# A change to a kernel

A Trainium2 kernel in Tile for eight cores. Each change is traced through the code before it is run; then its result is given, and at the end why.

## The inputs

From the reference program:

~~~python
D_MODEL = 2048
BATCH = 1
SEQ = 256
DEPTH = 1
HEAD_DIM = 128
N_HEADS = D_MODEL // HEAD_DIM
N_HEADS_SB = N_HEADS // 2
N_HEADS_DIL = N_HEADS - N_HEADS_SB
D_SB = N_HEADS_SB * HEAD_DIM
D_DIL = N_HEADS_DIL * HEAD_DIM
QKV_WIDTH = 3 * (D_SB + D_DIL)
DILATED_BRANCHES = ((128, 1), (512, 4), (2048, 16))
QUERY_BLOCK = 128
D_FF = 5504
CONV_WIDTH = 3
ROPE_THETA = 10000.0
RMS_EPS = 1e-6
kernel_name = 'hybrid_stickbreaking_dilated_convffn_layer'
_drawn_inputs = setup_float32
def setup_float32(seed: int = 0) -> dict:
    key = jax.random.key(0)
    ks = jax.random.split(key, 16)
    f32 = jnp.float32
    def gain(k, n):
        return 1.0 + 0.05 * jax.random.normal(k, (DEPTH, n), f32)
    return {
        'x': jax.random.normal(ks[0], (BATCH, SEQ, D_MODEL), f32),
        'pre_mix_gain': gain(ks[1], D_MODEL),
        'post_mix_gain': gain(ks[2], D_MODEL),
        'pre_ffn_gain': gain(ks[3], D_MODEL),
        'post_ffn_gain': gain(ks[4], D_MODEL),
        'w_in': jax.random.normal(ks[5], (DEPTH, D_MODEL, QKV_WIDTH), f32) * D_MODEL ** -0.5,
        'sb_out_gain': gain(ks[6], D_SB),
        'dil_out_gain': gain(ks[7], D_DIL),
        'w_out': jax.random.normal(ks[8], (DEPTH, D_SB + D_DIL, D_MODEL), f32) * (D_SB + D_DIL) ** -0.5,
        'w_up': jax.random.normal(ks[9], (DEPTH, D_MODEL, 2 * D_FF), f32) * D_MODEL ** -0.5,
        'conv_w': jax.random.normal(ks[10], (DEPTH, CONV_WIDTH, 2 * D_FF), f32) * CONV_WIDTH ** -0.5,
        'conv_b': 0.02 * jax.random.normal(ks[11], (DEPTH, 2 * D_FF), f32),
        'w_down': jax.random.normal(ks[12], (DEPTH, D_FF, D_MODEL), f32) * D_FF ** -0.5,
    }
def setup_float32(seed=0):
    import zlib
    import numpy as np
    out = dict(_drawn_inputs(seed))
    spreads = {}
    factors = {'conv_b': 3.435}
    for name, (base, spread) in spreads.items():
        noise = np.random.default_rng([zlib.crc32(name.encode()), seed]).standard_normal(out[name].shape)
        drawn = base * np.exp(spread * noise) if base else spread * noise
        out[name] = __import__('jax').numpy.asarray(drawn.astype(out[name].dtype))
    for name, factor in factors.items():
        out[name] = (out[name] * factor).astype(out[name].dtype)
    return out
def setup_inputs():
    return {k: jnp.asarray(v).astype(jnp.bfloat16) for k, v in setup_float32(0).items()}
~~~

## The kernel

This version passes the check below.

~~~python
import math
import numpy as np
import concourse.bass as bass
from concourse import mybir
BF = mybir.dt.bfloat16
F32 = mybir.dt.float32
I32 = mybir.dt.int32
ACT = mybir.ActivationFunctionType
ALU = mybir.AluOpType
AX = mybir.AxisListType
D = 2048
FF = 5504
FL = FF // 8
EPS = 1e-6
NEG = -1e30
CORES = ("core_a", "core_b", "hbm")
def input_shard_spec():
    return {
        "w_out": (None, None, CORES),
        "w_down": (None, None, CORES),
    }
def _bf16(a):
    import ml_dtypes
    return np.asarray(a, dtype=np.float32).astype(ml_dtypes.bfloat16)
def _constants():
    i = np.arange(128)
    kk, qq = i[:, None], i[None, :]
    def dil_count(d):
        ok = d >= 0
        return (ok & (d <= 128)).astype(int) + (ok & (d % 4 == 0)) + (ok & (d % 16 == 0))
    hi = np.zeros((2, 128, 2, 128), np.float32)
    lo = np.zeros((2, 128, 2, 128), np.float32)
    for b, d in enumerate([qq + 128 - kk, qq - kk]):
        hi[0, :, b] = np.where(d > 0, 0.0, NEG)
        c = dil_count(d)
        lg = np.where(c > 0, np.log(np.maximum(c, 1)), NEG).astype(np.float32)
        h = _bf16(lg).astype(np.float32)
        hi[1, :, b] = h
        lo[1, :, b] = np.where(c > 0, lg - h, 0.0)
    tri = np.where(kk >= qq, -1.0, 0.0)
    ones = np.ones((128, 1), np.float32)
    inv = 10000.0 ** (-np.arange(0, 128, 2, dtype=np.float32) / np.float32(128))
    ang = np.arange(256, dtype=np.float32)[None, :] * inv.astype(np.float32)[:, None]
    cos = np.concatenate([np.cos(ang), np.cos(ang)], 0)
    sin = np.concatenate([np.sin(ang), np.sin(ang)], 0)
    rot = np.zeros((128, 128), np.float32)
    for d in range(64):
        rot[d + 64, d] = -1.0
        rot[d, d + 64] = 1.0
    s = 128.0 ** -0.25
    per = []
    for t in range(2):
        sb, dl = float(t == 0), float(t == 1)
        per.append(np.concatenate([
            (cos if t else np.ones_like(cos)) * s, (sin if t else np.zeros_like(sin)) * s, rot, ones * sb, ones * dl,
            hi[t].reshape(128, 256), lo[t].reshape(128, 256), tri * sb,
        ], 1))
    per = np.stack([per[r // 4] for r in range(8)])
    return _bf16(per), _bf16(np.eye(128))
def kernel(tc, ins, outs):
    nc = tc.nc
    out = outs[0]
    per_np, eye_np = _constants()
    per_d = nc.inline_tensor(per_np, name="per_core_tables")
    eye_d = nc.inline_tensor(eye_np, name="eye_table")
    WP = per_np.shape[2]
    sp, dve, act, pe, pool = nc.sync, nc.vector, nc.scalar, nc.tensor, nc.gpsimd
    from contextlib import ExitStack
    with ExitStack() as st:
        sb = st.enter_context(tc.sbuf_pool(name="sb", bufs=1))
        ps = st.enter_context(tc.psum_pool(name="ps", bufs=1))
        def T(shape, dt, name, tag=None):
            return sb.tile(shape, dt, name=name, **({"tag": tag} if tag else {}))
        def PS(shape, dt, name, bank):
            return ps.tile(shape, dt, name=name, tag=f"bank{bank}")
        HV = range(2)
        og = [T([128, 8, 256], BF, f"og{h}") for h in HV]
        mg = [T([128, 8, 256], BF, f"mg{h}") for h in HV]
        sg1 = [T([8, 128], F32, f"sga{h}") for h in HV]
        sg2 = [T([8, 256], F32, f"sgb{h}") for h in HV]
        yg = [[T([128, 8, 256], BF, f"yg{h}{p}") for p in range(3)] for h in HV]
        fg = [T([128, 8, 256], BF, f"fg{h}") for h in HV]
        tg = [T([128, 8, 1], F32, f"tg{h}") for h in HV]
        shared_bufs = og + mg + sg1 + sg2 + yg[0] + yg[1] + fg + tg
        cc = st.enter_context(tc.collective(
            replica_groups=[list(range(8))], shared_outs=[b[:] for b in shared_bufs], sems=len(shared_bufs) + 2))
        sems = iter(cc.sems)
        def gather(buf, mine, rows=False):
            s = next(sems)
            inc = cc.remote_dma_broadcast_einops(buf[:], mine, remote_sem=s,
                                                 repeat="R p f -> S (R p) f" if rows else "R p f -> S p R f")
            trigger = cc.last_trigger
            cc.wait_inc(s, inc, acquire=[buf[:]])
            return trigger
        act.preload_act_table_set("natural_log_exp_and_others")
        eye = T([128, 128], BF, "eye")
        rowsA = T([40, 128], BF, "rowsA")
        act.dma_start(out=rowsA[0:16, :], in_=ins["pre_mix_gain"].rearrange("o (k p) -> (o k) p", p=128))
        act.dma_start(out=eye[:], in_=eye_d[:, :])
        act.dma_start(out=rowsA[16:32, :], in_=ins["pre_ffn_gain"].rearrange("o (k p) -> (o k) p", p=128))
        x = ins["x"][0]
        xs = T([128, 2, 2048], BF, "xs", tag="xs")
        for c in range(4):
            sp.dma_start(out=xs[:, :, c * 512:(c + 1) * 512], in_=x.rearrange("(h p) c -> p h c", p=128)[:, :, c * 512:(c + 1) * 512])
        pid = sp.partition_id()
        c256 = pid * 256
        w_in = ins["w_in"][0].rearrange("(k p) c -> p k c", p=128)
        woff = (pid % 4) * 256 + (pid // 4) * 3072
        hoff = (pid % 4) * 256
        win = [T([128, 4, 3, 256], BF, f"win{k}", tag=f"w{k}") for k in range(4)]
        def load_win(kc, g):
            return sp.dma_start(out=win[kc][:, :, g, :], in_=w_in[:, kc * 4:kc * 4 + 4, bass.ds(woff + g * 1024, 256)])
        tab = T([128, WP], BF, "tab")
        per_r = per_d[bass.ds(pid, 1), :, :].rearrange("o p w -> (o p) w")
        for kc in range(4):
            for g in range(2):
                load_win(kc, g)
        sp.dma_start(out=tab[:, 0:642], in_=per_r[:, 0:642])
        load_win(0, 2)
        sp.dma_start(out=tab[:, 642:], in_=per_r[:, 642:])
        bulk = [load_win(kc, 2) for kc in range(1, 4)]
        for row, name, off in ((32, "post_mix_gain", c256), (34, "pre_ffn_gain", c256), (36, "sb_out_gain", hoff), (38, "dil_out_gain", hoff)):
            sp.dma_start(out=rowsA[row:row + 2, :], in_=ins[name][:, bass.ds(off, 256)].rearrange("o (k p) -> (o k) p", p=128))
        xo = T([128, 2, 256], BF, "xo")
        bulk.append(sp.dma_start(out=xo[:], in_=x.rearrange("(h p) c -> p h c", p=128)[:, :, bass.ds(c256, 256)]))
        DEPTH = 4
        def sync_after(i, j, why):
            tc.add_manual_dep(i.ins, j.ins.name, mybir.DependencyInfo(mybir.DependencyClass.Sync, mybir.DependencyReason.DATA), reason=why)
        def paced(**kw):
            i = sp.dma_start(**kw)
            if len(bulk) >= DEPTH:
                sync_after(i, bulk[-DEPTH], "pace bulk loads")
            bulk.append(i)
            return i
        wo = T([128, 16, 256], BF, "wo", tag="xs")
        w_o = ins["w_out"][0].rearrange("(k p) c -> p k c", p=128)
        for i in range(4):
            paced(out=wo[:, i * 4:i * 4 + 4], in_=w_o[:, i * 4:i * 4 + 4])
        g3b = T([128, 256], BF, "g3b")
        sp.dma_start(out=g3b[:], in_=ins["post_ffn_gain"][:, bass.ds(c256, 256)].to_broadcast([128, 256]))
        rowsB = T([8, FL], BF, "rowsB")
        cw, cb = ins["conv_w"][0], ins["conv_b"]
        fo = pid * FL
        for g in range(2):
            o = fo + g * FF
            sp.dma_start(out=rowsB[g * 4:g * 4 + 3, :], in_=cw[:, bass.ds(o, FL)])
            sp.dma_start(out=rowsB[g * 4 + 3:g * 4 + 4, :], in_=cb[:, bass.ds(o, FL)])
        w_up = ins["w_up"][0].rearrange("(k p) c -> p k c", p=128)
        wuA = [T([128, 8, 752], BF, f"wuA{i}") for i in range(2)]
        wuB = [T([128, 8, 624], BF, f"wuB{i}") for i in range(2)]
        w_up_loads = []
        for grp in (((wuA, 0, 0, 0, 320), (wuB, 0, 1, 0, 256)), ((wuB, 256, 0, 320, 688),), ((wuA, 320, 1, 256, 688),)):
            for i in range(2):
                for dst, o, g, a, b in grp:
                    for k0 in range(0, 8, 2):
                        w_up_loads.append(paced(out=dst[i][:, k0:k0 + 2, o:o + b - a], in_=w_up[:, i * 8 + k0:i * 8 + k0 + 2, bass.ds(fo + g * FF + a, b - a)]))
        wdt = [T([128, 12, 256], BF, f"wd{i}", tag=f"w{i}") for i in range(4)]
        w_dn = ins["w_down"][0].rearrange("(r f) c -> f r c", r=8)
        tiles = [(0, 128), (128, 256), (320, 448), (448, 576), (576, 688), (256, 320)]
        for j in range(6):
            a, b = tiles[j]
            for r in range(0, 8, 4):
                i, e = divmod(j * 8 + r, 12)
                paced(out=wdt[i][0:b - a, e:e + 4, :], in_=w_dn[a:b, r:r + 4])
        def wup(k, g, j):
            a, b = tiles[j]
            if j == 5:
                return wuA[k // 8][:, k % 8, 256:384]
            if g == 0:
                return wuA[k // 8][:, k % 8, a:b] if b <= 320 else wuB[k // 8][:, k % 8, a - 64:b - 64]
            return wuB[k // 8][:, k % 8, a:b] if b <= 256 else wuA[k // 8][:, k % 8, a + 64:b + 64]
        cosT, sinT, rotm, flags = tab[:, 0:256], tab[:, 256:512], tab[:, 512:640], tab[:, 640:642]
        m_hi, m_lo, tri = tab[:, 642:898], tab[:, 898:1154], tab[:, 1154:1282]
        E = mybir.EngineType
        st.enter_context(tc.manual_schedule(engines={E.PE, E.DVE, E.Activation, E.Pool}))
        warm = T([128, 512], BF, "warm")
        dve.memset(warm[:], 0.0)
        eyef = T([128, 128], F32, "eyef")
        ones256 = T([128, 256], BF, "ones256")
        pool.memset(ones256[:], 1.0)
        epsc = T([128, 1], F32, "epsc")
        pool.memset(epsc[:], EPS)
        onesm = T([128, 128], BF, "onesm")
        pool.memset(onesm[:], 1.0 / 128.0)
        ones8 = T([8, 128], F32, "ones8")
        pool.memset(ones8[:], 1.0)
        usA = [T([128, 2, 130], F32, f"usA{j}") for j in range(6)]
        for j in range(6):
            pool.memset(usA[j][:, :, 0:2], 0.0)
        ys = [[T([128, 2, 128], BF, f"ys{h}{p}") for p in range(3)] for h in HV]
        for h in HV:
            pool.memset(ys[h][2][:], 0.0)
        pool.tensor_copy(eyef[:], eye[:])
        def keep_warm(n, bank):
            w = PS([128, 512], F32, "wps", bank)
            for _ in range(n):
                pe.matmul(w[:], lhsT=warm[:, 0:128], rhs=warm[:], start=True, stop=True)
        keep_warm(6, 3)
        gA = T([128, 40], F32, "gA")
        pt = PS([128, 32], BF, "ptA", 2)
        pe.transpose(pt[:], rowsA[0:32, :], eye[0:32, 0:32])
        dve.tensor_copy(gA[:, 0:32], pt[:])
        keep_warm(1, 3)
        hT = T([128, 16, 256], BF, "hT", tag="hT")
        x2T = T([128, 16, 256], BF, "x2T", tag="x2T")
        sxp = T([128, 2, 4], F32, "sxp")
        junk = T([128, 512], BF, "junk")
        qk = [PS([128, 4, 128], F32, f"qk{h}", h) for h in HV]
        ptx = []
        def x2_chunk(q):
            for kk in range(4):
                k = q * 4 + kk
                act.activation(x2T[:, k, :], ptx[q][:, kk, :], ACT.Copy, scale=gA[:, 16 + k:17 + k])
        for q in range(4):
            ptx.append(PS([128, 4, 256], BF, f"ptx{q}", 4 + q))
            for h in HV:
                for kk in range(4):
                    k = q * 4 + kk
                    pe.transpose(ptx[q][:, kk, h * 128:(h + 1) * 128], xs[:, h, k * 128:(k + 1) * 128], eye[:])
            for h in HV:
                act.activation(junk[:], xs[:, h, q * 512:(q + 1) * 512], ACT.Square, accum_out=sxp[:, h, q:q + 1])
            for kk in range(4):
                k = q * 4 + kk
                dve.tensor_scalar(out=hT[:, k, :], in0=ptx[q][:, kk, :], scalar1=gA[:, k:k + 1], scalar2=None, op0=ALU.mult)
            if q == 1:
                x2_chunk(0)
        for q in range(1, 4):
            x2_chunk(q)
        def qk_mm(h, ks):
            for k in ks:
                for n in range(4):
                    i, g = divmod(n, 2)
                    pe.matmul(qk[h][:, n, :], lhsT=win[k // 4][:, k % 4, g, i * 128:(i + 1) * 128], rhs=hT[:, k, h * 128:(h + 1) * 128],
                              start=(k == 0 and n == 0), stop=(k == 15 and n == 3))
        def v_mm(h, ks):
            for k in ks:
                pe.matmul(vp[h][:], lhsT=hT[:, k, h * 128:(h + 1) * 128], rhs=win[k // 4][:, k % 4, 2, :],
                          start=(k == 0), stop=(k == 15))
        sx = T([128, 2], F32, "sx")
        dve.reduce_sum(out=sx[:], in_=sxp[:], axis=AX.X)
        def rsqrt_mean(dst, src, tmp):
            act.activation(tmp, src, ACT.Ln, scale=1.0 / D, bias=epsc[:])
            return act.activation(dst, tmp, ACT.Exp, scale=-0.5)
        sxb = T([128, 256], F32, "sxb")
        r0b = T([128, 256], BF, "r0b")
        cosr = T([128, 256], BF, "cosr")
        sinr = T([128, 256], BF, "sinr")
        f32t = T([128, 256], F32, "f32t")
        keep_warm(2, 3)
        qk_mm(0, range(0, 4))
        qk_mm(1, range(0, 4))
        spx = PS([128, 256], F32, "spx", 3)
        for h in HV:
            pe.matmul(spx[:, h * 128:(h + 1) * 128], lhsT=sx[:, h:h + 1].to_broadcast([128, 128]), rhs=eyef[:], start=True, stop=True)
        rsqrt_mean(r0b[:], spx[:], f32t[:])
        act.activation(sxb[:], spx[:], ACT.Copy)
        r0 = T([128, 2], F32, "r0")
        r0t = T([128, 2], F32, "r0t")
        rsqrt_mean(r0[:], sx[:], r0t[:])
        qk_mm(0, range(4, 8))
        qk_mm(0, range(8, 12))
        qk_mm(1, range(4, 6))
        qk_mm(0, range(12, 16))
        def each(name, shape, dt, tag=None):
            return [T(shape, dt, f"{name}{h}", tag=tag and f"{tag}{h}") for h in HV]
        q0, t1, t2 = each("q0_", [128, 4, 128], BF, "gl"), each("t1_", [128, 4, 128], BF, "ta"), each("t2_", [128, 4, 128], BF, "tb")
        qr = [T([128, 4, 128], BF, f"qr{h}") for h in HV]
        za, spl, P = ([T([128, 2, 1 + h, 128], dt, f"{n}{h}", tag=f"{n}{h}") for h in HV] for n, dt in (("za", F32), ("spl", BF), ("P", BF)))
        mx, dg, sq = each("mx", [128, 2], F32), each("dgm", [128, 2, 128], BF), each("sq", [128, 2, 2, 128], BF)
        d2, oT, vs = each("d2_", [128, 2, 128], F32), each("oT", [128, 2, 128], BF), each("vs", [128, 256], BF)
        TS = [slice(h * 128, (h + 1) * 128) for h in HV]
        isf = T([128, 2], F32, "isf")
        nall, ndil, dones, sones = (T([128, 128], BF, n) for n in ("nall", "ndil", "dones", "sones"))
        def bc(ap, n, at=1):
            shape = list(ap.shape)
            shape.insert(at, n)
            return ap.unsqueeze(at).to_broadcast(shape)
        def rope_a(h):
            act.activation(q0[h][:], qk[h][:], ACT.Copy)
            dve.tensor_tensor(out=t1[h][:], in0=q0[h][:], in1=bc(cosr[:, TS[h]], 4), op=ALU.mult)
        def rope_b(h, bank):
            rp = PS([128, 4, 128], F32, f"rp{h}", bank)
            pe.matmul(rp[:], lhsT=rotm, rhs=q0[h][:], start=True, stop=True)
            dve.tensor_tensor(out=t2[h][:], in0=rp[:], in1=bc(sinr[:, TS[h]], 4), op=ALU.mult)
            dve.tensor_tensor(out=qr[h][:], in0=t1[h][:], in1=t2[h][:], op=ALU.add)
        def scores(name, h, last, bank):
            t = PS([128, 2, 1 + h, 128], F32, f"{name}{h}", bank)
            a = 0 if h else 128
            for n, m in enumerate((m_hi, m_lo)):
                pe.matmul(t[:].rearrange("p i b q -> p i (b q)"), lhsT=eye[:], rhs=bc(m[:, a:256], 2), start=(n == 0), stop=False)
            for i in HV:
                for b in range(1 + h):
                    pe.matmul(t[:, i, b, :], lhsT=qr[b][:, 2 * i + 1, :], rhs=qr[h][:, 2 * i, :], start=False, stop=(last and i == 1 and b == h))
            return t
        def sp_a(h, z):
            dve.tensor_scalar(out=za[h][:].bitcast(I32), in0=z[:].bitcast(I32), scalar1=0x7fffffff, scalar2=None, op0=ALU.bitwise_and)
            act.activation(za[h][:], za[h][:], ACT.Exp, scale=-1.0)
            act.activation(za[h][:], za[h][:], ACT.Ln, bias=1.0)
        def sp_b(h, z):
            dve.scalar_tensor_tensor(out=spl[h][:], in0=z[:], scalar=0.0, in1=za[h][:], op0=ALU.max, op1=ALU.add)
        def row_max(h, bank):
            t = PS([128, 2, 128 * (1 + h)], F32, f"zq{h}", bank)
            for b in range(1 + h):
                m = m_hi[:, 0:128] if b < h else m_hi[:, 128:256]
                pe.matmul(t[:, :, b * 128:(b + 1) * 128], lhsT=m, rhs=bc(eye[:], 2), start=(b == 0), stop=False)
            for i in HV:
                for b in range(1 + h):
                    pe.matmul(t[:, i, b * 128:(b + 1) * 128], lhsT=qr[h][:, 2 * i, :], rhs=qr[b][:, 2 * i + 1, :], start=False, stop=(i == 1 and b == h))
            return t
        def max_dg(h, t):
            dve.reduce_max(out=mx[h][:], in_=t[:], axis=AX.X)
            for i in HV:
                dve.tensor_scalar(out=dg[h][:, i, :], in0=eye[:], scalar1=mx[h][:, i:i + 1], scalar2=None, op0=ALU.mult)
        def probs(h, z2):
            pe.matmul(z2[:], lhsT=ndil[:], rhs=bc(dg[h][:], 1 + h, 2), start=False, stop=False)
            if h:
                pe.matmul(z2[:, :, 0, :], lhsT=nall[:], rhs=spl[h][:, :, 1, :], start=False, stop=False)
            pe.matmul(z2[:], lhsT=tri, rhs=spl[h][:], start=False, stop=True)
            act.activation(P[h][:], z2[:], ACT.Exp)
        def heads_a(h, bank):
            n = PS([128, 2, 2, 128], F32, f"nd{h}", bank)
            for i in HV:
                for b in range(1 + h):
                    pe.matmul(n[:, 0, i, :], lhsT=vs[b][:, i * 128:(i + 1) * 128], rhs=P[h][:, i, b, :], start=(b == 0), stop=(b == h))
            pe.matmul(n[:, 1], lhsT=sones[:], rhs=ones256[:], start=True, stop=False)
            for b in range(1 + h):
                pe.matmul(n[:, 1], lhsT=dones[:], rhs=P[h][:, :, b, :], start=False, stop=(b == h))
            act.activation(sq[h][:, 0], n[:, 0], ACT.Square)
            act.activation(sq[h][:, 1], n[:, 1], ACT.Square, scale=math.sqrt(EPS))
            return n
        def heads_b(h, n, bank):
            ss = PS([128, 2, 128], F32, f"ss{h}", bank)
            for a in range(2):
                pe.matmul(ss[:], lhsT=onesm[:], rhs=sq[h][:, a], start=(a == 0), stop=(a == 1))
            act.activation(d2[h][:], ss[:], ACT.Ln)
            act.activation(d2[h][:], d2[h][:], ACT.Exp, scale=-0.5)
        def heads_c(h, n):
            for i in HV:
                dve.scalar_tensor_tensor(out=oT[h][:, i, :], in0=n[:, 0, i, :], scalar=hg[:, i:i + 1], in1=d2[h][:, i, :], op0=ALU.mult, op1=ALU.mult)
            return gather(og[h], oT[h][:].rearrange("p i t -> p (i t)"))
        dve.tensor_tensor(out=cosr[:], in0=r0b[:], in1=cosT, op=ALU.mult)
        dve.tensor_tensor(out=sinr[:], in0=r0b[:], in1=sinT, op=ALU.mult)
        pool.tensor_copy(isf[:], flags)
        for t, src, col, m in ((nall, ones256, 0, -1.0), (ndil, ones256, 1, -1.0), (dones, ones256, 1, 1.0), (sones, onesm, 0, 1.0)):
            pool.tensor_scalar(out=t[:], in0=src[:, 0:128], scalar1=isf[:, col:col + 1], scalar2=m, op0=ALU.mult, op1=ALU.mult)
        rope_a(0)
        qk_mm(1, range(6, 8))
        rope_b(0, 4)
        vp = [PS([128, 256], F32, "vp0", 2)]
        v_mm(0, range(0, 8))
        zA = scores("z", 0, True, 5)
        sp_a(0, zA)
        zqA = row_max(0, 6)
        max_dg(0, zqA)
        sp_b(0, zA)
        yA = scores("y", 0, False, 7)
        v_mm(0, range(8, 16))
        act.activation(vs[0][:], vp[0][:], ACT.Copy, scale=r0[:, 0:1])
        probs(0, yA)
        hg = T([128, 2], F32, "hg")
        gg = T([128, 2], F32, "gg")
        ptb = PS([128, 8], BF, "ptb", 3)
        pe.transpose(ptb[:], rowsA[32:40, :], eye[32:40, 32:40])
        dve.tensor_copy(gA[:, 32:40], ptb[:])
        dve.tensor_scalar(out=hg[:], in0=gA[:, 36:38], scalar1=isf[:, 0:1], scalar2=None, op0=ALU.mult)
        dve.scalar_tensor_tensor(out=hg[:], in0=gA[:, 38:40], scalar=isf[:, 1:2], in1=hg[:], op0=ALU.mult, op1=ALU.add)
        dve.tensor_tensor(out=gg[:], in0=gA[:, 32:34], in1=gA[:, 34:36], op=ALU.mult)
        qk_mm(1, range(8, 10))
        nA = heads_a(0, 0)
        qk_mm(1, range(10, 12))
        heads_b(0, nA, 4)
        ogA = heads_c(0, nA)
        qk_mm(1, range(12, 16))
        rope_a(1)
        vp.append(PS([128, 256], F32, "vp1", 3))
        v_mm(1, range(0, 8))
        rope_b(1, 5)
        v_mm(1, range(8, 16))
        act.activation(vs[1][:], vp[1][:], ACT.Copy, scale=r0[:, 1:2])
        zB = scores("z", 1, True, 6)
        sp_a(1, zB)
        zqB = row_max(1, 4)
        max_dg(1, zqB)
        xoT = T([128, 2, 256], BF, "xoT")
        pxo = PS([128, 2, 256], BF, "pxo", 5)
        for c in range(2):
            for h in HV:
                pe.transpose(pxo[:, c, TS[h]], xo[:, h, c * 128:(c + 1) * 128], eye[:])
        act.activation(xoT[:], pxo[:], ACT.Copy)
        ms, sqm, mraw, m1 = (each(n, [128, 2, 128], BF) for n in ("ms", "sqm", "mraw", "m1"))
        prod = each("prod", [128, 2, 2, 128], BF)
        st1, st2r = each("st1", [1, 128], F32), each("st2r", [1, 256], F32)
        def out_proj(h, c, bank):
            mp = PS([128, 128], F32, f"mp{h}{c}", bank)
            for i in range(2):
                for r in range(8):
                    pe.matmul(mp[:], lhsT=wo[:, 2 * r + i, c * 128:(c + 1) * 128], rhs=og[h][:, r, TS[i]],
                              start=(i == 0 and r == 0), stop=(i == 1 and r == 7))
            act.activation(sqm[h][:, c], mp[:], ACT.Square)
            dve.tensor_scalar(out=ms[h][:, c], in0=mp[:], scalar1=gg[:, c:c + 1], scalar2=None, op0=ALU.mult)
            act.activation(mraw[h][:, c], mp[:], ACT.Copy)
        def mix_send(h, bank):
            s1 = PS([1, 128], F32, f"s1_{h}", bank)
            for c in range(2):
                pe.matmul(s1[:], lhsT=ones256[:, 0:1], rhs=sqm[h][:, c], start=(c == 0), stop=(c == 1))
            dve.tensor_copy(st1[h][:], s1[:])
            gather(sg1[h], st1[h][:], rows=True)
            return gather(mg[h], ms[h][:].rearrange("p c t -> p (c t)"))
        def cross_a(h):
            for c in range(2):
                dve.tensor_scalar(out=m1[h][:, c], in0=mraw[h][:, c], scalar1=gA[:, 32 + c:33 + c], scalar2=None, op0=ALU.mult)
            dve.tensor_tensor(out=prod[h][:, :, 0], in0=m1[h][:], in1=xoT[:, :, TS[h]], op=ALU.mult)
            dve.tensor_tensor(out=prod[h][:, :, 1], in0=m1[h][:], in1=m1[h][:], op=ALU.mult)
        def cross_b(h, bank):
            s2 = PS([1, 256], F32, f"s2_{h}", bank)
            for c in range(2):
                pe.matmul(s2[:], lhsT=ones256[:, 0:1], rhs=prod[h][:, c], start=(c == 0), stop=(c == 1))
            dve.tensor_copy(st2r[h][:], s2[:])
            gather(sg2[h], st2r[h][:], rows=True)
        r1w = each("r1w", [128, 128], BF)
        r1f, tq, r2s = (each(n, [128, 128], F32) for n in ("r1f", "tq", "r2s"))
        r1t, r2t = (each(n, [128, 128], F32, "rt") for n in ("r1t", "r2t"))
        x1T = T([128, 2, 16, 128], BF, "x1T", tag="hT")
        def mix_norm(h, bank):
            p = PS([128, 128], F32, f"sm{h}", bank)
            pe.matmul(p[:], lhsT=ones8[:], rhs=sg1[h][:], start=True, stop=True)
            rsqrt_mean(r1w[h][:], p[:], r1t[h][:])
            act.activation(r1f[h][:], r1t[h][:], ACT.Exp, scale=-0.5)
        def x1_chunk(h, q):
            dst = x1T[:, h, q * 4:q * 4 + 4, :]
            dve.tensor_tensor(out=dst, in0=mg[h][:, q * 2:q * 2 + 2].rearrange("p r (c t) -> p (r c) t", c=2), in1=bc(r1w[h][:], 4), op=ALU.mult)
            dve.tensor_tensor(out=dst, in0=dst, in1=x2T[:, q * 4:q * 4 + 4, TS[h]], op=ALU.add)
        def x1_norm(h, bank):
            p = PS([128, 2, 128], F32, f"sn{h}", bank)
            pe.matmul(p[:], lhsT=ones8[:], rhs=sg2[h][:], start=True, stop=True)
            t = tq[h][:]
            dve.tensor_tensor(out=t, in0=r1f[h][:], in1=p[:, 1], op=ALU.mult)
            dve.scalar_tensor_tensor(out=t, in0=p[:, 0], scalar=2.0, in1=t, op0=ALU.mult, op1=ALU.add)
            dve.tensor_tensor(out=t, in0=t, in1=r1f[h][:], op=ALU.mult)
            dve.tensor_tensor(out=t, in0=t, in1=sxb[:, TS[h]], op=ALU.add)
            return rsqrt_mean(r2s[h][:], t, r2t[h][:])
        x1o = [T([128, 256], BF, f"x1o{h}") for h in HV]
        def residual(h, bank):
            mn = PS([128, 256], BF, f"mn{h}", bank)
            dve.tensor_tensor(out=m1[h][:], in0=m1[h][:], in1=bc(r1w[h][:], 2), op=ALU.mult)
            for c in range(2):
                pe.transpose(mn[:, c * 128:(c + 1) * 128], m1[h][:, c], eye[:])
            dve.tensor_tensor(out=x1o[h][:], in0=mn[:], in1=xo[:, h, :], op=ALU.add)
            gather(og[h], x1o[h][:])
        gB = T([128, 48], F32, "gB")
        def conv_params(bank):
            ptc = PS([128, 7, 8], BF, "ptc", bank)
            for j, (a, b) in enumerate(tiles[:5] + [(256, 384), (192, 320)]):
                pe.transpose(ptc[0:b - a, j, :], rowsB[:, a:b], eye[0:8, 0:8])
            dve.tensor_copy(gB[:, 0:32], ptc[:, 0:4, :].rearrange("p j s -> p (j s)"))
            dve.tensor_copy(gB[0:112, 32:40], ptc[0:112, 4, :])
            dve.tensor_copy(gB[0:64, 40:44], ptc[0:64, 5, 0:4])
            dve.tensor_copy(gB[64:128, 40:44], ptc[64:128, 6, 4:8])
        class Tile:
            def __init__(self, j, h, bank, acc):
                self.j, self.h, self.bank, self.tag = j, h, bank, acc
                self.n = tiles[j][1] - tiles[j][0] if j < 5 else 128
                self.G = 1 if j == 5 else 2
                self.u = None
            def mm(self, ks=range(16), gs=(0, 1)):
                if self.u is None:
                    self.u = PS([128, 2, 128], F32, f"u{self.j}{self.h}", self.bank)
                    self.first = True
                for k in ks:
                    for g in gs[:self.G]:
                        pe.matmul(self.u[0:self.n, g, :], lhsT=wup(k, g, self.j), rhs=x1T[:, self.h, k, :],
                                  start=self.first, stop=(k == 15 and g == self.G - 1))
                        self.first = False
            def conv_a(self):
                n, G, j, h = self.n, self.G, self.j, self.h
                self.us = us = usA[j] if h == 0 else T([128, 2, 130], F32, f"usB{j}", tag=("za1", "spl1")[j % 2])
                if h:
                    dve.tensor_copy(us[0:n, 0:G, 0:2], usA[j][0:n, 0:G, 128:130])
                dve.tensor_tensor(out=us[0:n, 0:G, 2:130], in0=self.u[0:n, 0:G, :], in1=bc(r2s[h][0:n, :], G), op=ALU.mult)
                self.acc = T([128, 2, 128], F32, f"acc{j}{h}", tag=self.tag)
                for g in range(G):
                    col = j * 8 + g * 4
                    act.activation(self.acc[0:n, g], us[0:n, g, 2:130], ACT.Identity, scale=gB[0:n, col + 2:col + 3], bias=gB[0:n, col + 3:col + 4])
            def conv_b(self):
                n = self.n
                for g in range(self.G):
                    for tap in (1, 0):
                        col = self.j * 8 + g * 4 + tap
                        dve.scalar_tensor_tensor(out=self.acc[0:n, g], in0=self.us[0:n, g, tap:tap + 128], scalar=gB[0:n, col:col + 1], in1=self.acc[0:n, g], op0=ALU.mult, op1=ALU.add)
            def gelu(self):
                self.gl = T([128, 128], F32, f"gel{self.j}{self.h}", tag=f"gl{self.j % 2}")
                if self.j < 5:
                    return act.activation(self.gl[0:self.n], self.acc[0:self.n, 0], ACT.Gelu_apprx_tanh)
                return act.activation(self.gl[64:128], self.acc[0:64, 0], ACT.Gelu_apprx_tanh)
            def send(self):
                j, n, y = self.j, self.n, ys[self.h][self.j // 2]
                if j < 5:
                    dve.tensor_tensor(out=y[0:n, j % 2], in0=self.gl[0:n], in1=self.acc[0:n, 1], op=ALU.mult)
                else:
                    dve.tensor_tensor(out=y[0:64, 1], in0=self.gl[64:128], in1=self.acc[64:128, 0], op=ALU.mult)
                if j % 2:
                    gather(yg[self.h][j // 2], y[:].rearrange("p a t -> p (a t)"))
        def down(h, j):
            n = tiles[j][1] - tiles[j][0]
            for r in range(8):
                pe.matmul(fp[h][:], lhsT=yg[h][j // 2][0:n, r, TS[j % 2]], rhs=wdt[(j * 8 + r) // 12][0:n, (j * 8 + r) % 12, :],
                          start=(j == 0 and r == 0), stop=(j == 5 and r == 7))
        out_proj(0, 0, 0)
        out_proj(0, 1, 2)
        sp_b(1, zB)
        yB = scores("y", 1, False, 7)
        mgA = mix_send(0, 5)
        probs(1, yB)
        cross_a(0)
        conv_params(6)
        nB = heads_a(1, 1)
        cross_b(0, 4)
        heads_b(1, nB, 3)
        keep_warm(2, 4)
        mix_norm(0, 5)
        x1_chunk(0, 0)
        ogB = heads_c(1, nB)
        for q in range(1, 4):
            x1_chunk(0, q)
        A = [Tile(j, 0, (0, 2, 4, 5, 6, 0)[j], ("ta0", "tb0", "ta1", "tb1", "ta0", "tb0")[j]) for j in range(6)]
        B = [Tile(j, 1, (1, 3, 2, 4, 5, 6)[j], ("ta1", "tb1", "ta0", "tb0", "ta1", "tb1")[j]) for j in range(6)]
        for q in range(4):
            ks = range(q * 4, q * 4 + 4)
            A[0].mm(ks)
            A[1].mm(ks)
            if q == 1:
                x1_norm(0, 4)
            if q == 2:
                out_proj(1, 0, 1)
                out_proj(1, 1, 3)
        mix_send(1, 7)
        cross_a(1)
        A[0].conv_a()
        A[1].conv_a()
        A[2].mm(range(8), (0,))
        cross_b(1, 7)
        A[0].conv_b()
        A[1].conv_b()
        for t in A[2:5]:
            t.mm(range(8 if t is A[2] else 0, 16), (0,))
        mix_norm(1, 7)
        for q in range(4):
            x1_chunk(1, q)
        for q in range(4):
            ks = range(q * 4, q * 4 + 4)
            B[0].mm(ks)
            if q == 1:
                last = x1_norm(1, 7)
                with tc.issue_after(last.ins):
                    act.preload_act_table_set("gelu_apprx_tanh_and_others")
        for t in A[0:2]:
            t.gelu()
            t.send()
        B[1].mm()
        residual(0, 7)
        residual(1, 7)
        seq = [B[0], B[1], A[2], A[3], A[4], A[5], B[2], B[3], B[4], B[5]]
        prev = None
        for t in seq:
            if t in A:
                t.mm(gs=(1,) if t.j < 5 else (0, 1))
            elif t.j >= 2:
                t.mm()
            t.conv_a()
            if prev:
                prev.send()
            t.conv_b()
            last = t.gelu()
            prev = t
        with tc.issue_after(last.ins):
            act.preload_act_table_set("natural_log_exp_and_others")
        prev.send()
        st2 = T([128, 2], F32, "st2")
        fs = [T([128, 256], BF, f"fs{h}") for h in HV]
        s2 = T([128, 2], F32, "s2")
        r3 = T([128, 2], F32, "r3")
        r3t = T([128, 2], F32, "r3t")
        fin = T([128, 2, 2048], BF, "fin", tag="hT")
        sc = T([128, 2, 512], BF, "sc", tag="x2T")
        fp = [PS([128, 256], F32, f"fp{h}", (7, 1)[h]) for h in HV]
        for h in HV:
            for j in range(6):
                down(h, j)
            act.activation(junk[:, 0:256], fp[h][:], ACT.Square, accum_out=st2[:, h:h + 1])
            gather(tg[h], st2[:, h:h + 1])
            dve.tensor_tensor(out=fs[h][:], in0=fp[h][:], in1=g3b[:], op=ALU.mult)
            gather(fg[h], fs[h][:])
            dve.reduce_sum(out=s2[:, h:h + 1], in_=tg[h][:].rearrange("p r s -> p s r"), axis=AX.X)
            rsqrt_mean(r3[:, h:h + 1], s2[:, h:h + 1], r3t[:, h:h + 1])
            f, x1 = fg[h][:].rearrange("p r c -> p (r c)"), og[h][:].rearrange("p r c -> p (r c)")
            cs = [slice(c * 512, (c + 1) * 512) for c in range(4)]
            def store(c):
                sp.dma_start(out=out[0, h * 128:(h + 1) * 128, cs[c]], in_=fin[:, h, cs[c]])
            for n, c in enumerate((1, 3)):
                act.activation(sc[:, n, :], f[:, cs[c]], ACT.Copy, scale=r3[:, h:h + 1])
                dve.scalar_tensor_tensor(out=fin[:, h, cs[c - 1]], in0=f[:, cs[c - 1]], scalar=r3[:, h:h + 1], in1=x1[:, cs[c - 1]], op0=ALU.mult, op1=ALU.add)
                store(c - 1)
                dve.tensor_tensor(out=fin[:, h, cs[c]], in0=sc[:, n, :], in1=x1[:, cs[c]], op=ALU.add)
                store(c)
~~~

## The check

Each version is built for the chip and then run in the instruction-level simulator with its race detector on. The run must end, and the outputs must be finite and agree with the reference within bounds. A version can fail by a data race, a semaphore race, a deadlock, NaN or inf, wrong values, a read of memory that it has not written, or a refusal by the build. The simulator fills memory that was never written with NaN and refuses most reads of bytes that still belong to an earlier tile. Tile gives a tile its slot at its first write; tiles of one tag take their slots in the order in which the code first writes them, while other ready work may be reordered; a deadlock over slots is found when the kernel is built.

## Change 1, to the kernel above

~~~diff
--- before.py
+++ after.py
@@ -92,12 +92,12 @@
             trigger = cc.last_trigger
             cc.wait_inc(s, inc, acquire=[buf[:]])
             return trigger
-        act.preload_act_table_set("natural_log_exp_and_others")
         eye = T([128, 128], BF, "eye")
         rowsA = T([40, 128], BF, "rowsA")
+        act.dma_start(out=eye[:], in_=eye_d[:, :])
         act.dma_start(out=rowsA[0:16, :], in_=ins["pre_mix_gain"].rearrange("o (k p) -> (o k) p", p=128))
-        act.dma_start(out=eye[:], in_=eye_d[:, :])
         act.dma_start(out=rowsA[16:32, :], in_=ins["pre_ffn_gain"].rearrange("o (k p) -> (o k) p", p=128))
+        act.preload_act_table_set("natural_log_exp_and_others")
         x = ins["x"][0]
         xs = T([128, 2, 2048], BF, "xs", tag="xs")
         for c in range(4):
@@ -195,12 +195,8 @@
             w = PS([128, 512], F32, "wps", bank)
             for _ in range(n):
                 pe.matmul(w[:], lhsT=warm[:, 0:128], rhs=warm[:], start=True, stop=True)
-        keep_warm(6, 3)
+        keep_warm(7, 3)
         gA = T([128, 40], F32, "gA")
-        pt = PS([128, 32], BF, "ptA", 2)
-        pe.transpose(pt[:], rowsA[0:32, :], eye[0:32, 0:32])
-        dve.tensor_copy(gA[:, 0:32], pt[:])
-        keep_warm(1, 3)
         hT = T([128, 16, 256], BF, "hT", tag="hT")
         x2T = T([128, 16, 256], BF, "x2T", tag="x2T")
         sxp = T([128, 2, 4], F32, "sxp")
@@ -217,15 +213,16 @@
                 for kk in range(4):
                     k = q * 4 + kk
                     pe.transpose(ptx[q][:, kk, h * 128:(h + 1) * 128], xs[:, h, k * 128:(k + 1) * 128], eye[:])
+            if q == 0:
+                pt = PS([128, 32], BF, "ptA", 2)
+                pe.transpose(pt[:], rowsA[0:32, :], eye[0:32, 0:32])
+                dve.tensor_copy(gA[:, 0:32], pt[:])
             for h in HV:
                 act.activation(junk[:], xs[:, h, q * 512:(q + 1) * 512], ACT.Square, accum_out=sxp[:, h, q:q + 1])
             for kk in range(4):
                 k = q * 4 + kk
                 dve.tensor_scalar(out=hT[:, k, :], in0=ptx[q][:, kk, :], scalar1=gA[:, k:k + 1], scalar2=None, op0=ALU.mult)
-            if q == 1:
-                x2_chunk(0)
-        for q in range(1, 4):
-            x2_chunk(q)
+        x2_chunk(0)
         def qk_mm(h, ks):
             for k in ks:
                 for n in range(4):
@@ -246,9 +243,8 @@
         cosr = T([128, 256], BF, "cosr")
         sinr = T([128, 256], BF, "sinr")
         f32t = T([128, 256], F32, "f32t")
-        keep_warm(2, 3)
+        keep_warm(3, 3)
         qk_mm(0, range(0, 4))
-        qk_mm(1, range(0, 4))
         spx = PS([128, 256], F32, "spx", 3)
         for h in HV:
             pe.matmul(spx[:, h * 128:(h + 1) * 128], lhsT=sx[:, h:h + 1].to_broadcast([128, 128]), rhs=eyef[:], start=True, stop=True)
@@ -257,6 +253,9 @@
         r0 = T([128, 2], F32, "r0")
         r0t = T([128, 2], F32, "r0t")
         rsqrt_mean(r0[:], sx[:], r0t[:])
+        for q in range(1, 4):
+            x2_chunk(q)
+        qk_mm(1, range(0, 4))
         qk_mm(0, range(4, 8))
         qk_mm(0, range(8, 12))
         qk_mm(1, range(4, 6))
@@ -507,74 +506,76 @@
                           start=(j == 0 and r == 0), stop=(j == 5 and r == 7))
         out_proj(0, 0, 0)
         out_proj(0, 1, 2)
+        conv_params(6)
+        mgA = mix_send(0, 5)
         sp_b(1, zB)
         yB = scores("y", 1, False, 7)
-        mgA = mix_send(0, 5)
+        cross_a(0)
         probs(1, yB)
-        cross_a(0)
-        conv_params(6)
+        cross_b(0, 4)
+        mix_norm(0, 5)
         nB = heads_a(1, 1)
-        cross_b(0, 4)
+        x1_chunk(0, 0)
+        x1_chunk(0, 1)
         heads_b(1, nB, 3)
-        keep_warm(2, 4)
-        mix_norm(0, 5)
-        x1_chunk(0, 0)
         ogB = heads_c(1, nB)
-        for q in range(1, 4):
-            x1_chunk(0, q)
-        A = [Tile(j, 0, (0, 2, 4, 5, 6, 0)[j], ("ta0", "tb0", "ta1", "tb1", "ta0", "tb0")[j]) for j in range(6)]
-        B = [Tile(j, 1, (1, 3, 2, 4, 5, 6)[j], ("ta1", "tb1", "ta0", "tb0", "ta1", "tb1")[j]) for j in range(6)]
+        x1_chunk(0, 2)
+        x1_chunk(0, 3)
+        TAGS = ("ta0", "tb0", "ta1", "tb1")
+        A = [Tile(j, 0, (0, 2, 4, 5, 6, 0)[j], TAGS[(0, 1, 2, 3, 2, 3)[j]]) for j in range(6)]
+        B = [Tile(j, 1, (1, 3, 2, 4, 5, 6)[j], TAGS[(0, 1, 0, 1, 2, 3)[j]]) for j in range(6)]
         for q in range(4):
             ks = range(q * 4, q * 4 + 4)
             A[0].mm(ks)
             A[1].mm(ks)
-            if q == 1:
+            if q == 0:
                 x1_norm(0, 4)
-            if q == 2:
-                out_proj(1, 0, 1)
-                out_proj(1, 1, 3)
+        A[0].conv_a()
+        A[1].conv_a()
+        out_proj(1, 0, 1)
+        out_proj(1, 1, 3)
+        A[0].conv_b()
+        A[2].mm(range(8), (0,))
         mix_send(1, 7)
         cross_a(1)
-        A[0].conv_a()
-        A[1].conv_a()
-        A[2].mm(range(8), (0,))
+        A[2].mm(range(8, 16), (0,))
         cross_b(1, 7)
-        A[0].conv_b()
         A[1].conv_b()
-        for t in A[2:5]:
-            t.mm(range(8 if t is A[2] else 0, 16), (0,))
+        A[3].mm(gs=(0,))
+        A[4].mm(gs=(0,))
         mix_norm(1, 7)
-        for q in range(4):
-            x1_chunk(1, q)
-        for q in range(4):
-            ks = range(q * 4, q * 4 + 4)
-            B[0].mm(ks)
-            if q == 1:
-                last = x1_norm(1, 7)
-                with tc.issue_after(last.ins):
-                    act.preload_act_table_set("gelu_apprx_tanh_and_others")
+        x1_chunk(1, 0)
+        x1_chunk(1, 1)
+        A[2].mm(gs=(1,))
+        A[2].conv_a()
+        x1_chunk(1, 2)
+        x1_chunk(1, 3)
+        last = x1_norm(1, 7)
+        with tc.issue_after(last.ins):
+            act.preload_act_table_set("gelu_apprx_tanh_and_others")
+        A[2].conv_b()
+        A[3].mm(gs=(1,))
+        A[3].conv_a()
         for t in A[0:2]:
             t.gelu()
             t.send()
-        B[1].mm()
-        residual(0, 7)
-        residual(1, 7)
-        seq = [B[0], B[1], A[2], A[3], A[4], A[5], B[2], B[3], B[4], B[5]]
-        prev = None
-        for t in seq:
-            if t in A:
-                t.mm(gs=(1,) if t.j < 5 else (0, 1))
-            elif t.j >= 2:
-                t.mm()
-            t.conv_a()
-            if prev:
-                prev.send()
-            t.conv_b()
+        seq = [A[2], A[3], B[0], B[1], A[4], A[5], B[2], B[3], B[4], B[5]]
+        for n, t in enumerate(seq):
+            if n + 1 < len(seq) and n:
+                nx = seq[n + 1]
+                nx.mm(gs=(1,) if nx is A[4] else (0, 1))
+                nx.conv_a()
+            if t is not A[2]:
+                t.conv_b()
             last = t.gelu()
-            prev = t
+            if n:
+                seq[n - 1].send()
+            if n == 3:
+                residual(0, 7)
+                residual(1, 7)
         with tc.issue_after(last.ins):
             act.preload_act_table_set("natural_log_exp_and_others")
-        prev.send()
+        seq[-1].send()
         st2 = T([128, 2], F32, "st2")
         fs = [T([128, 256], BF, f"fs{h}") for h in HV]
         s2 = T([128, 2], F32, "s2")
~~~

### Trace

1. Hunks in order.
- The ACT preamble is reordered: `eye` DMA first, table preload last.
- `keep_warm(7, 3)` replaces 6 plus 1. The `ptA` transpose (bank 2) and the `gA[:, 0:32]` copy move into `q == 0`.
- `x2_chunk(0)` now follows the q loop. Chunks 1 to 3 move behind `rsqrt_mean(r0...)`, and `qk_mm(1, range(0, 4))` follows them.
- `keep_warm(3, 3)` replaces 2.
- In the mixing section, `conv_params(6)` (bank 6) and `mix_send(0, 5)` (bank 5) move ahead of `sp_b(1, zB)`. The `cross_a`, `cross_b`, `mix_norm` and `x1_chunk` calls are re-interleaved, and one `keep_warm(2, 4)` goes.
- Tile accumulator tags change for A[4], A[5] and B[0..5].
- The A/B feed-forward order is rebuilt as a lookahead loop.

2. Preamble: does anything read `eye` or `rowsA` earlier than before? The DMAs write the same bytes, and the readers are traced later, so tile tracking orders them. The preload names the same set. Closed.

3. `gA`: is it read before it is written? At q=0 the order is the eight transposes into `ptx0`, then `pe.transpose(pt[:], rowsA[0:32, :], ...)`, then `dve.tensor_copy(gA[:, 0:32], pt[:])`, and only then `dve.tensor_scalar(out=hT..., scalar1=gA[:, k:k + 1])`. The first ACT reader, `x2_chunk(0)`, comes after all four trips. Bank 2 has no earlier tile, and its next one, `vp0`, comes much later. The write precedes every read.

4. Late `x2_chunk(1..3)`: do banks 5, 6 and 7 get retaken first? `ptx1`, `ptx2` and `ptx3` hold them. The next tiles there are `scores("z", 0, True, 5)`, `row_max(0, 6)` and `scores("y", 0, False, 7)`, all traced after the chunks. `rope_b(0, 4)` follows chunk 0. On ACT, the `rsqrt_mean` of `spx` needs `qk_mm(0, range(0, 4))` and the two `spx` matmuls on PE, none of which waits for a late chunk. Bank 3 runs `wps`, `wps`, `spx` in trace order, and `spx` is drained by the `r0b` and `sxb` activations before `ptb` takes the bank. No cycle here.

5. Who holds bank 6 when `conv_params(6)` arrives? The last lines naming it are `zqA = row_max(0, 6)`, finished by `max_dg(0, zqA)`, and then `zB = scores("z", 1, True, 6)`. Between that and the new call stand `row_max(1, 4)`, `pxo` in bank 5, and `out_proj` in banks 0 and 2. So `zB` is the tile of tag `bank6`; with `bufs=1` the tag has a single slot.

6. Which accesses does `zB` have? PE writes it in `scores`. `sp_a(1, zB)` reads it on DVE through `in0=z[:].bitcast(I32)`. `sp_b(1, zB)` reads it on DVE with `dve.scalar_tensor_tensor(out=spl[h][:], in0=z[:], ...)`. That second read is its last accessor, so the slot is released only after it.

7. New trace order: `out_proj(0, 0, 0)`, `out_proj(0, 1, 2)`, `conv_params(6)`, `mix_send(0, 5)`, `sp_b(1, zB)`. Inside `conv_params`, `ptc = PS([128, 7, 8], BF, "ptc", bank)` is first written by `pe.transpose(ptc[0:b - a, j, :], ...)` at j=0. That write needs the slot of tag `bank6`, hence the release of `zB`, hence the DVE read in `sp_b(1, zB)`.

8. Can DVE reach `sp_b` without `ptc`? `st.enter_context(tc.manual_schedule(engines={E.PE, E.DVE, E.Activation, E.Pool}))` names DVE and PE, so their instructions stay in the written order. On DVE, `dve.tensor_copy(gB[:, 0:32], ptc[:, 0:4, :]...)` and the three further `gB` copies come before `sp_b`. The first of them reads `ptc` and waits for the PE transposes. The Trainium skill states VectorE's queue is strict FIFO, so the chip would not pass a later DVE instruction around it either.

9. The loop by hand: PE transpose j=0 waits for the release of `zB`; the release waits for `sp_b` on DVE; `sp_b` stands behind the `gB` copy; the `gB` copy waits for the PE transposes j=0 to 6. All four edges are fixed by the code and depend on no timing. In the old order `sp_b(1, zB)` stood before `conv_params(6)`, so the copy did not precede the release.

10. Could `ptc` take another place? `PS` fixes `tag=f"bank{bank}"` in the pool opened with `bufs=1`, and the allocation happens at the first write. Its slot is bank 6 alone, and the cycle stands.

11. The remaining moved banks, briefly. `mix_send(0, 5)` follows `pxo`, whose reader `act.activation(xoT[:], pxo[:], ACT.Copy)` is earlier. `cross_b(0, 4)` follows `max_dg(1, zqB)`. `yB` takes bank 7 after `probs(0, yA)`, and `heads_a(1, 1)` takes bank 1 after the `rope_a(1)` read of `qk1`. These are ordered.

12. Accumulator tags in the lookahead loop. At n=1, B[0] takes `ta0` after `A[0].send()`. At n=2, B[1] takes `tb0` after `A[1].send()`. At n=3, A[4] takes `ta1`, and A[2] was sent at n=1. At n=4, A[5] takes `tb1`, and A[3] was sent at n=2. At n=5, B[2] takes `ta0`, and B[0] was sent at n=3. At n=8, B[5] takes `tb1` with A[5] sent at n=6. Every old holder's last read is traced first.

13. Gelu tags: B[0] takes `gl0` at n=2 after A[2]'s send at n=1; B[1] takes `gl1` at n=3 after A[3]'s send at n=2; A[4] takes `gl0` at n=4 after B[0]'s send at n=3. `usB2` takes `za1` at n=5, after `B[0].conv_b()` at n=2. Those close too.

14. Gather semaphores: shared buffers number 2+2+2+2+6+2+2 = 18, plus 2 gives 20. The gathers are the same 18 plus two residuals, 20 in all; only their order changes, and each has its own semaphore.

15. Weighing: the one fault found is the `bank6` cycle of steps 5 to 9, certain on every schedule and met when slots are assigned, before any value is computed. The forecast is a deadlock over the PSUM slot, which the build should find.

Verdict before the run: it deadlocks (chance of passing: 3 in 100).

### Result

The version deadlocked.

~~~text
concourse.bass_interp.DeadlockException: Deadlock detected!
Tile ptc_731 (needed by I-732, InstMatmult from kernel.py::453) is waiting for a slot of tag 'bank6' of pool 'ps' (bufs=1); all of that tag's slots are held by z1_634.
If the tiles on a line above must be live at the same time, raise bufs= for their tag or give some of them another tag.
Core 0, ins I-733, InstMatmult from kernel.py::453 deadlocked waiting for instruction I-732, InstMatmult from kernel.py::453 to start in instruction I-733
Core 0, ins I-734, InstMatmult from kernel.py::453 deadlocked waiting for instruction I-732, InstMatmult from kernel.py::453 to start in instruction I-734
Core 0, ins I-736, InstMatmult from kernel.py::453 deadlocked waiting for instruction I-734, InstMatmult from kernels/tile_own_4
~~~

## Trying a fix

Steps 5 to 9 found it: `ptc_731` is `ptc` of `conv_params(6)`, needed by I-732; holder `z1_634` is `zB`. I-733, I-734 and I-736 queue behind it; the message is cut. Bank 3, empty since `vs[1]` read `vp1`, keeps the new call order.

~~~diff
--- before.py
+++ after.py
@@ -507,5 +507,5 @@
         out_proj(0, 0, 0)
         out_proj(0, 1, 2)
-        conv_params(6)
+        conv_params(3)
         mgA = mix_send(0, 5)
         sp_b(1, zB)
~~~

In `bank3` the previous tile `vp1` is last read by the earlier `vs[1]` activation, and `ss1` of `heads_b(1, nB, 3)` comes after all `gB` copies. `zB` keeps bank 6 through `sp_b`, until A[4] takes it. No space or semaphore count changes. The accumulator, gelu and `usB` rotations close when recounted. Left over is a hidden race or value fault in the rebuilt feed-forward loop, which looks unlikely. Chance of passing: 90 in 100.

The patched version passed the check.

The pass confirms that `conv_params(3)` cures the build's deadlock; it was not run on a chip. All of the change's order is kept. What goes is the use of bank 6: `ptc` now shares `bank3`, so `ss1` of `heads_b(1, nB, 3)` waits for the `gB` copies. Moving `conv_params(6)` behind `sp_b(1, zB)` is another place to mend, which no run tested. The race or value fault that the forecast left open did not show.

## Why change 1 failed

The first write of a tile whose tag has a single slot waits for every access of the earlier tile, so none of those accesses may wait for that write, through data or through the written order of an engine. Here the last read of `zB` stands behind the readers of `ptc` on DVE, which is kept in written order. The rule comes from `bufs=1` together with `manual_schedule`; the DVE edge is read from the code. In the first passing kernel `conv_params(6)` stood after `sp_b(1, zB)`, and that order protected it.

On a chip. The build stops while the instructions are being ordered, so no program exists and nothing reaches a chip.

The trace in hindsight. A statement of step 1 is false: it says that the accumulator tags of `B[0..5]` change. Beside A[4] and A[5], only B[0] and B[1] get new tags, and B[2] to B[5] keep `ta0`, `tb0`, `ta1` and `tb1`. Step 12 uses the right tags, and the verdict does not rest on step 1. Steps 5 to 9 decided it, and they hold. The recounts hold too: seven transposes and four `gB` copies, 18 shared buffers and 20 gathers for 20 semaphores, and the accumulator and gelu tags of the lookahead loop. The trace named no second fault, and the patched version's pass showed none. Its pass bears out steps 11 to 14 for the check, since the lines they trace are the same there.

To carry over. When a block that takes a one-slot PSUM tag is moved earlier under a manual schedule, find the tag's current holder and follow what each of its remaining accesses waits for, through data and through the written order of each engine. None of these chains may reach the new tile's first write; a reader of the new tile that stands in front of the holder's last read on one engine is enough to close the loop.
